# A change to a kernel

A Trainium2 kernel in raw Bass for eight cores. Each change is traced through the code before it is run; then its result is given, and at the end why.

## The inputs

From the reference program:

~~~python
D_MODEL = 1024
BATCH = 2
SEQ = 8192
DEPTH = 1
D_MIX = D_MODEL
CONF_WIDTH = D_MIX // 2
SCONV_WIDTH = D_MIX - CONF_WIDTH
CONF_KERNEL = 31
SCONV_KERNEL = 3
D_IN = 2 * CONF_WIDTH + 3 * SCONV_WIDTH
N_GROUPS = 4
EXPERTS_PER_GROUP = 4
N_EXPERTS = N_GROUPS * EXPERTS_PER_GROUP
TOP_K_IN_GROUP = 2
D_EXPERT = 256
D_PLE = 256
LN_EPS = 1e-5
ALPHA = (2.0 * DEPTH) ** 0.25
BETA = (8.0 * DEPTH) ** -0.25
def setup_inputs(seed: int = 0) -> dict:
    key = jax.random.key(seed)
    ks = jax.random.split(key, 32)
    f32 = jnp.float32
    nrm = lambda k, shape, s: jax.random.normal(k, shape, f32) * s
    L = DEPTH
    return {
        "x": nrm(ks[0], (BATCH, SEQ, D_MODEL), 1.0),
        "p": nrm(ks[1], (DEPTH, BATCH, SEQ, D_PLE), 1.0),
        "ln_in_g": 1.0 + nrm(ks[2], (D_MODEL,), 0.02),
        "ln_in_b": nrm(ks[3], (D_MODEL,), 0.02),
        "w_in": nrm(ks[4], (L, D_MODEL, D_IN), D_MODEL ** -0.5),
        "b_in": nrm(ks[5], (L, D_IN), 0.02),
        "conf_dw_w": nrm(ks[6], (L, CONF_KERNEL, CONF_WIDTH), CONF_KERNEL ** -0.5),
        "conf_dw_b": nrm(ks[7], (L, CONF_WIDTH), 0.02),
        "conf_ln_g": 1.0 + nrm(ks[8], (L, CONF_WIDTH), 0.02),
        "conf_ln_b": nrm(ks[9], (L, CONF_WIDTH), 0.02),
        "sc_w": nrm(ks[10], (L, SCONV_KERNEL, SCONV_WIDTH), SCONV_KERNEL ** -0.5),
        "sc_b": nrm(ks[11], (L, SCONV_WIDTH), 0.02),
        "w_out": nrm(ks[12], (L, D_MIX, D_MODEL), BETA * D_MIX ** -0.5),
        "b_out": nrm(ks[13], (L, D_MODEL), 0.02),
        "ln1_g": 1.0 + nrm(ks[14], (L, D_MODEL), 0.02),
        "ln1_b": nrm(ks[15], (L, D_MODEL), 0.02),
        "w_rg": nrm(ks[16], (L, D_MODEL, N_GROUPS), D_MODEL ** -0.5),
        "b_rg": nrm(ks[17], (L, N_GROUPS), 0.01),
        "w_re": nrm(ks[18], (L, D_MODEL, N_EXPERTS), D_MODEL ** -0.5),
        "b_re": nrm(ks[19], (L, N_EXPERTS), 0.01),
        "w_gate": nrm(ks[20], (L, N_EXPERTS, D_MODEL, D_EXPERT), D_MODEL ** -0.5),
        "w_up": nrm(ks[21], (L, N_EXPERTS, D_MODEL, D_EXPERT), D_MODEL ** -0.5),
        "w_down": nrm(ks[22], (L, N_EXPERTS, D_EXPERT, D_MODEL), BETA * D_EXPERT ** -0.5),
        "w_pg": nrm(ks[23], (L, D_MODEL, D_MODEL), D_MODEL ** -0.5),
        "b_pg": nrm(ks[24], (L, D_MODEL), 0.02),
        "w_pp": nrm(ks[25], (L, D_PLE, D_MODEL), BETA * D_PLE ** -0.5),
        "ln2_g": 1.0 + nrm(ks[26], (L, D_MODEL), 0.02),
        "ln2_b": nrm(ks[27], (L, D_MODEL), 0.02),
    }
~~~

## The kernel

This version passes the check below. Parts that the changes do not touch are left out, as marked.

~~~python
import contextlib
import numpy as np
import concourse.bass as bass
import concourse.mybir as mybir
from concourse.bass_utils import run_bass_kernel_spmd
F32 = mybir.dt.float32
I32 = mybir.dt.int32
BF16 = mybir.dt.bfloat16
AF = mybir.ActivationFunctionType
ALU = mybir.AluOpType
AX = mybir.AxisListType
NCORES = 8
SBUF0 = 16512
SBUF_SIZE = 212800
NT = 2048
HALO = 32
D = 1024
DIN = 2560
NE = 16
DE = 256
DPLE = 256
NSLOT = 128
NCLASS = 24
EPS = 1e-5
ALPHA = 2.0 ** 0.25
BIG = 1.0e30
PP_BIN = 0
PP_LNG = 20
PP_LNB = 28
PP_DWW = 36
PP_DWB = 160
PP_CLG = 164
PP_CLB = 168
PP_SCW = 172
PP_SCB = 184
PP_MASK = 188
PP_N = 189
R_LNIG, R_LNIB, R_L1G, R_L1B, R_L2G, R_L2B, R_BOUT, R_BPG, R_CDB = [i * 1024 for i in range(9)]
class SemBook:
    def __init__(self, nc, stack):
        self.nc = nc
        self.stack = stack
        self.by_name = {}
    def __call__(self, name):
        if name not in self.by_name:
            self.by_name[name] = self.nc.alloc_semaphore(name="s_" + name)
        return self.by_name[name]
class Turn:
    def __init__(self, sem):
        self.eng = None
        self.sem = sem
        self.n = 0
    def on(self, eng):
        self.eng = eng
        return self
    def step(self, ins):
        ins.then_inc(self.sem, 1)
        self.n += 1
    def sync(self):
        if self.n:
            self.eng.wait_ge(self.sem, self.n)
class Area:
    def __init__(self, nc, start, end):
        self.nc = nc
        self.at = SBUF0 + start
        self.end = SBUF0 + end
    def __call__(self, name, shape, dtype):
        size = 2 if dtype == BF16 else 4
        for n in shape[1:]:
            size *= n
        t = self.nc.alloc_sbuf_tensor_at(name, shape, dtype, offset=self.at)
        self.at += (size + 31) // 32 * 32
        assert self.at <= self.end, (name, self.at - SBUF0)
        return t
def build_nc():
    nc = bass.Bass("TRN2", target_bir_lowering=False)
    dt_in = lambda n, s: nc.dram_tensor(n, s, F32, kind="ExternalInput").ap()
# ... lines 78 to 94 left out
    out = nc.dram_tensor("out", [NT, D], F32, kind="ExternalOutput").ap()
    x1_dram = nc.dram_tensor("x1_spill", [NT, D], F32).ap()
    xh_dram = nc.dram_tensor("xh_spill", [NT + NSLOT, D], BF16).ap()
    y_dram = nc.dram_tensor("y_spill", [NT, D], F32).ap()
    flags_dram = nc.dram_tensor("flags_spill", [1, 16], I32).ap()
# ... lines 100 to 104 left out
    with contextlib.ExitStack() as st:
        sm = SemBook(nc, st)
        dve_in_order = Turn(sm("dve_in_order"))
        banks = [st.enter_context(nc.psum_tensor("pb%d" % i, [128, 512], F32)) for i in range(8)]
        def bkb(i):
            return banks[i][:].bitcast(BF16)
        keep = Area(nc, 0, 12288)
        idf = keep("idf", [128, 128], F32)
        idb = keep("idb", [128, 128], BF16)
        ones_b = keep("ones_b", [128, 128], BF16)
        pps = keep("pps", [128, PP_N], F32)
        brow_b = keep("brow_b", [1, 1024], BF16)
        brow_hl = keep("brow_hl", [33, 1024], BF16)
        mv_in = keep("mv_in", [128, 17, 2], F32)
        rs_in = keep("rs_in", [128, 17], F32)
        idx = keep("idx", [128, 28], I32)
        wts = keep("wts", [128, 28, 4], F32)
        comb = keep("comb", [128, 16, 4, 4], F32)
        scr = keep("scr", [1, 64], F32)
        idxf = keep("idxf", [128, 28], F32)
        bits = keep("bits", [128, 8], F32)
        bits_i = keep("bits_i", [128, 1], I32)
        hot_at = keep.at - SBUF0
        hot = keep("hot", [128, 4, 128], F32)
        hoto = keep("hoto", [128, 4, 128], F32)
        def ppc(c, n=1):
            return pps[:, c:c + n]
        slabs = Area(nc, 12288, 63488)
        xt4 = slabs("xt4", [128, 4, 1024], F32)
        xnT = [slabs("xnT0", [128, 8, 512], BF16)]
        wslab = [slabs("wslab%d" % i, [128, 8, 384], BF16) for i in range(3)]
        xnT.append(slabs("xnT1", [128, 8, 512], BF16))
        wob = Area(nc, 63488, 79872)("wob", [128, 8, 1024], BF16)
        wt = Area(nc, 79872, 116736)("wt", [128, 32, 16, 9, 4], BF16)
        NRES = 5
        one = Area(nc, 116736, SBUF_SIZE)
        res = [one("res%d" % i, [128, 1024], F32) for i in range(NRES)]
        taps_at = Area(nc, 79872, 92160)
        res3 = [taps_at("resb%d" % i, [128, 1024], F32) for i in range(3)]
        cvo = one("cvo", [128, 4, 512], F32)
        bc_cb = one("bc_cb", [128, 512], F32)
        catA = one("catA", [128, 4, 512], BF16)
        catS = [one("catS%d" % i, [128, 4, 512], BF16) for i in range(2)]
        bc_ag = one("bc_ag", [128, 1024], F32)
        bc_g1 = one("bc_g1", [128, 1024], F32)
        bc_b1 = one("bc_b1", [128, 1024], F32)
        xTf = one("xTf", [128, 8, 128], F32)
        sv = [one("sv%d" % i, [128, 512], F32) for i in range(3)]
        tc = one("tc", [128, 4, 128], F32)
        cv = one("cv", [128, 2, 4, 129], F32)
        cvh = one("cvh", [128, 4, 4], F32)
        xhb = [one("xhb%d" % i, [128, 1024], BF16) for i in range(2)]
        G = one("G", [128, 16, 136], BF16)
        gl = [one("gl%d" % i, [128, 4, 136], BF16) for i in range(4)]
        xnTh = one("xnTh", [128, 8, 32], BF16)
        sth = one("sth", [128, 5, 2, 6], F32)
        htmp = [one("htmp%d" % i, [128, 32], F32) for i in range(4)]
        cst4 = one("cst4", [128, 4, 6], F32)
        cmv = one("cmv", [128, 4, 2], F32)
        crs = one("crs", [128, 4], F32)
        wr_sb = one("wr_sb", [128, 8, 20], F32)
        br_sb = one("br_sb", [128, 20], F32)
        tri_b = one("tri_b", [128, 128], BF16)
        cst_sb = one("cst_sb", [128, 149], F32)
        iota = cst_sb[:, 0:128]
        slotc = cst_sb[:, 144:145]
        prio = cst_sb[:, 145:149].unsqueeze(1).to_broadcast([128, 4, 4])
        lg = [one("lg%d" % i, [128, 4, 20], F32) for i in range(2)]
        st1 = one("st1", [128, 4, 2, 6], F32)
        mv1 = one("mv1", [128, 16, 2], F32)
        rs1 = one("rs1", [128, 16], F32)
        s4 = [one("s4_%d" % i, [128, 4], F32) for i in range(12)]
        s16 = [one("s16_%d" % i, [128, 4, 4], F32) for i in range(10)]
        sel16 = one("sel16", [128, 4, 4, 4], F32)
        oh6 = one("oh6", [128, 4, 6], F32)
        oh24 = one("oh24", [128, 4, NCLASS], BF16)
        oho = one("oho", [128, 4, 4], BF16)
        carry = [one("carry%d" % i, [128, NCLASS], BF16) for i in range(5)]
        carryo = [one("carryo%d" % i, [128, 4], BF16) for i in range(5)]
        red24 = one("red24", [128, NCLASS], F32)
        red4 = one("red4", [128, 4], F32)
        rk24 = one("rk24", [128, 4, NCLASS], F32)
        val5 = one("val5", [128, 4, 5], F32)
        mvt = one("mvt", [128, 4, 28, 5], F32)
        mvo = one("mvo", [128, 4, 28, 5], F32)
        start_ = Area(nc, 116736, 116736 + NRES * 4096)
        wk = start_("wk", [128, 576], F32)
        mask32 = start_("mask32", [128, 32], F32)
        wkb = start_("wkb", [128, 576], BF16)
        tri_f = start_("tri_f", [128, 128], F32)
        zrow = start_("zrow", [128, 1024], BF16)
        xth = start_("xth", [32, 1024], F32)
        brow_f = start_("brow_f", [33, 1024], F32)
        brow_f2 = start_("brow_f2", [33, 1024], F32)
        wt_taps = wt[:].rearrange("p j r m s -> p j (r m s)")
        xcb = [xt4[:, j, :].bitcast(BF16).rearrange("p (h d) -> p h d", h=2)[:, :, 0:512] for j in range(4)]
        xcbh = xth[:, :].bitcast(BF16).rearrange("p (h d) -> p h d", h=2)[:, :, 0:512]
        two = lambda a: a.rearrange("p (h d) -> p h d", h=2)
        chunk = lambda a, dc: a[:, dc // 4, dc % 4 * 128:dc % 4 * 128 + 128]
        hs = [slice(0, 512), slice(512, 1024)]
        gmax, m1, m2_, pm, e21, gsum, gp, w1, w2, rk, ovf, rk2 = s4
        eq, ohg, dg, exg, le, oh1, oh2, ohs, wv, tmp16 = s16
        bc4 = lambda a: a[:].unsqueeze(2).to_broadcast([128, 4, 4])
        NSLOTS = 43
        def res_of(g):
            return res[g % NRES] if g < 13 else res3[g - 13]
        def at_ct(p):
            return 8 * p + 7
        def at_out(g):
            return 8 * (g // 4) + 8 + g % 4
        def at_ln1(g):
            return 8 * (g // 4) + 12 + g % 4 if g < 12 else at_out(g) + 1
        def at_xt(g):
            return at_ln1(g) + 1
        def at_logit(g):
            return at_ln1(g) + 2
        def at_top(p):
            return (19, 27, 36, 39)[p]
        def tiles_at(k, slot_of, n=16):
            return [g for g in range(n) if slot_of(g) == k]
        def nproj(sl):
            return 2 if sl < 4 else 3
        use_order = [("xh",)] + [("x", 0, dc) for dc in range(8)]
        for k in range(NSLOTS):
            tt, sl = divmod(k, 8)
            if tt < 4:
                use_order += [("pj", tt, sl, c) for c in range(nproj(sl))]
            if tt == 0:
                use_order.append(("halo", sl))
            use_order += [("ct", p, i) for p in tiles_at(k, at_ct, 4) for i in range(4)]
            use_order += [("o", g, h) for g in tiles_at(k, at_out) for h in range(2)]
            if tt < 4 and sl in (4, 5):
                use_order += [("cv", tt, 2 * (sl - 4)), ("cv", tt, 2 * (sl - 4) + 1)]
            if tt < 3 and sl == 7:
                use_order += [("x", tt + 1, dc) for dc in range(8)]
            use_order += [("lg", g) for g in tiles_at(k, at_logit)]
            use_order += [("xt", g, h) for g in tiles_at(k, at_xt) for h in range(2)]
            use_order += [("rank", p) for p in range(4) if at_top(p) + 1 == k]
            use_order += [("rank2", p) for p in range(4) if at_top(p) + 2 == k]
        use_order.append(("counts",))
        USE = {key: n for n, key in enumerate(use_order)}
        def bank_of(*key):
            return banks[USE[key] % 7]
        def free_sem(*key):
            return sm("bank_free%d" % (USE[key] % 7))
        def slab_cols(sl):
            return (sl * 256, 256) if sl < 4 else (1024 + (sl - 4) * 384, 384)
        def rows_of(dram, g, first=0):
            r0 = first + 512 * (g // 4)
            return dram[r0:r0 + 512, :].rearrange("(u q) d -> q u d", q=4)[g % 4]
        wslot = []
        for base, i0, n in ((12288, 0, 4), (79872, 4, 3), (116736, 7, 5)):
            area = Area(nc, base, base + n * 12288)
            wslot += [(area("wgu%d" % i, [128, 8, 512], BF16), area("wd%d" % i, [128, 2, D], BF16)) for i in range(i0, i0 + n)]
        gu_half = lambda e_, h: w_gu[e_, :, 8 * DE * h:8 * DE * h + 8 * DE].rearrange("p (dc f) -> p dc f", dc=4)
        def load_expert(eng, e_, part):
            wgu, wd = wslot[e_ % 12]
            if part == 0:
                eng.dma_start(out=wgu[:, 0:4, :], in_=gu_half(e_, 0)).then_inc(
                    sm("w_exp%d" % (e_ % 12)), 16)
            elif part == 1:
                eng.dma_start(out=wgu[:, 4:8, :], in_=gu_half(e_, 1)).then_inc(
                    sm("w_exp%d" % (e_ % 12)), 16)
            else:
                eng.dma_start(out=wd[:], in_=w_down[e_].rearrange("p (fc d) -> p fc d", fc=2)).then_inc(
                    sm("w_exp%d" % (e_ % 12)), 16)
        def mixer_sync(eng):
            def full(*key):
                eng.wait_ge(sm("bank_full"), USE[key] + 1)
            for q in range(4):
                eng.dma_start(out=xth[8 * q:8 * q + 8, :],
                              in_=xs[0:HALO, :].rearrange("(u q) d -> q u d", q=4)[q]).then_inc(sm("xh_in"), 16)
            for j in range(4):
                eng.dma_start(out=xt4[:, j, :], in_=rows_of(xs, j, HALO)).then_inc(sm("rows_in%d" % j), 16)
                if j == 1:
                    eng.dma_start(out=wk[:], in_=wrow).then_inc(sm("wk_in"), 16)
                    eng.dma_start(out=mask32[:], in_=mask).then_inc(sm("wk_in"), 16)
            eng.dma_start(out=idf[:], in_=ident).then_inc(sm("ident_in"), 16)
            eng.dma_start(out=pps[:], in_=pp).then_inc(sm("pps_in"), 16)
            eng.dma_start(out=bc_cb[:], in_=rows[:, R_CDB:R_CDB + 512].partition_broadcast(128)).then_inc(sm("bc_cb_in"), 16)
            for part in (0, 32):
                eng.dma_start(out=brow_f[part:part + 1, :], in_=rows[:, R_BOUT:R_BOUT + 1024]).then_inc(sm("b_const_in"), 16)
                eng.dma_start(out=brow_f2[part:part + 1, :], in_=rows[:, R_LNIB:R_LNIB + 1024]).then_inc(sm("b_const_in"), 16)
            eng.dma_start(out=tri_f[:], in_=tri).then_inc(sm("b_const_in"), 16)
            for k in range(NSLOTS):
                tt, sl = divmod(k, 8)
                if tt < 3 and sl == 0:
                    full("x", tt, 7)
                    for j in range(4):
                        eng.dma_start(out=xt4[:, j, :], in_=rows_of(xs, 4 * (tt + 1) + j, HALO)).then_inc(
                            sm("rows_in%d" % j), 16)
                if tt < 4 and sl < 4:
                    eng.wait_ge(sm("glu_done"), 4 * tt + sl + 1)
                    if tt >= 1:
                        full("cv", tt - 1, sl)
                    for r_ in range(4):
                        eng.dma_start(out=G[:, 4 * sl + r_, :], in_=gl[sl][32 * r_:32 * r_ + 32, :, :]).then_inc(
                            sm("G_in%d" % sl), 16)
                if k == 4:
                    eng.dma_start(out=bc_ag[:], in_=rows[:, R_LNIG:R_LNIG + 1024].partition_broadcast(128)).then_inc(sm("ag_in"), 16)
                    eng.dma_start(out=cst_sb[:], in_=cst).then_inc(sm("l1_const_in"), 16)
                    eng.dma_start(out=wr_sb[:], in_=w_r_v).then_inc(sm("l1_const_in"), 16)
                if k == 8:
                    eng.dma_start(out=bc_g1[:], in_=rows[:, R_L1G:R_L1G + 1024].partition_broadcast(128)).then_inc(sm("l1_const_in"), 16)
                    eng.dma_start(out=bc_b1[:], in_=rows[:, R_L1B:R_L1B + 1024].partition_broadcast(128)).then_inc(sm("l1_const_in"), 16)
                    eng.dma_start(out=br_sb[:], in_=b_r.partition_broadcast(128)).then_inc(sm("l1_const_in"), 16)
                if k == 4:
                    eng.wait_ge(sm("zrow_done"), 1)
                    eng.dma_start(out=xh_dram[NT:NT + NSLOT, :], in_=zrow[:]).then_inc(sm("zrow_out"), 16)
                for g in tiles_at(k + 3, at_out):
                    if g == 0:
                        eng.wait_ge(sm("zrow_out"), 16)
                        eng.wait_ge(sm("wt_done"), 1)
                        eng.wait_ge(sm("brow_done"), 1)
                        eng.wait_ge(sm("tri_done"), 1)
                    if g == 13:
                        full("cv", 3, 3)
                    if NRES <= g < 13:
                        eng.wait_ge(sm("x1_out%d" % (g % NRES)), 16 * (g // NRES))
                        eng.wait_ge(sm("xhb_done"), g - NRES + 1)
                        full("xt", g - NRES, 1)
                    eng.dma_start(out=res_of(g)[:], in_=rows_of(xs, g, HALO)).then_inc(sm("res_in%d" % (g % NRES)), 16)
                for g in tiles_at(k, at_ln1):
                    eng.wait_ge(sm("x1_done"), g + 1)
                    eng.dma_start(out=rows_of(x1_dram, g), in_=res_of(g)[:]).then_inc(sm("x1_out%d" % (g % NRES)), 16)
            eng.wait_ge(sm("bits_done"), 1)
            eng.dma_start(out=flags_dram[0:1, 0:1], in_=bits_i[0:1, 0:1]).then_inc(sm("flags_out"), 16)
        def mixer_tensor(eng):
            def bank(*key):
                n = USE[key]
                if n >= 7:
                    eng.wait_ge(sm("bank_free%d" % (n % 7)), n // 7)
                return banks[n % 7]
            def transposes(tt):
                for j in range(4):
                    eng.wait_ge(sm("xcb_done"), 4 * tt + j + 1)
                for dc in range(8):
                    b = bank("x", tt, dc)[:].bitcast(BF16)
                    for j in range(4):
                        i_ = eng.transpose(b[:, j * 128:(j + 1) * 128], chunk(xcb[j], dc), idb[:])
                    i_.then_inc(sm("bank_full"), 1)
            eng.wait_ge(sm("idb_done"), 1)
            eng.wait_ge(sm("xcbh_done"), 1)
            b = bank("xh")[:].bitcast(BF16)
            for dc in range(8):
                i_ = eng.transpose(b[:, dc * 32:(dc + 1) * 32], chunk(xcbh, dc), idb[0:32, 0:32])
            i_.then_inc(sm("bank_full"), 1)
            transposes(0)
            for k in range(NSLOTS):
                tt, sl = divmod(k, 8)
                if tt < 4:
                    ws = wslab[k % 3]
                    eng.wait_ge(sm("w_in%d" % (k % 3)), 16 * (k // 3 + 1))
                    for c in range(nproj(sl)):
                        b = bank("pj", tt, sl, c)
                        for dc in range(8):
                            if sl == 0 and c == 0:
                                if tt == 0:
                                    eng.wait_ge(sm("xnT_odd" if dc % 2 else "xnT_done"), dc // 2 + 1)
                                else:
                                    eng.wait_ge(sm("xnT_done"), 8 * tt - 4 + dc + 1)
                            i_ = eng.matmul(b[:, :], ws[:, dc, c * 128:(c + 1) * 128], xnT[tt % 2][:, dc, :],
                                            start=dc == 0, stop=dc == 7)
                        i_.then_inc(sm("bank_full"), 1)
                if tt == 0:
                    if sl == 0:
                        eng.wait_ge(sm("xnTh_done"), 1)
                    b = bank("halo", sl)
                    for c in range(2):
                        for dc in range(8):
                            i_ = eng.matmul(b[:, c * 32:(c + 1) * 32], ws[:, dc, c * 128:(c + 1) * 128], xnTh[:, dc, :],
                                            start=dc == 0, stop=dc == 7)
                    i_.then_inc(sm("bank_full"), 1)
                for p in tiles_at(k, at_ct, 4):
                    eng.wait_ge(sm("c_norm"), 4 * p + 4)
                    for i in range(4):
                        b = bank("ct", p, i)
                        for s in range(4):
                            i_ = eng.transpose(b[:, s * 128:(s + 1) * 128], cvo[:, s, i * 128:(i + 1) * 128], idf[:])
                        i_.then_inc(sm("bank_full"), 1)
                for g in tiles_at(k, at_out):
                    p, q = divmod(g, 4)
                    qc = slice(q * 128, (q + 1) * 128)
                    if g == 0:
                        eng.wait_ge(sm("wob_in"), 32)
                        eng.wait_ge(sm("brow_done"), 1)
                    if q == 0:
                        for i in range(4):
                            n = USE["ct", p, i]
                            eng.wait_ge(sm("bank_free%d" % (n % 7)), n // 7 + 1)
                        eng.wait_ge(sm("short_done"), 4 * p + 4)
                    for h in range(2):
                        b = bank("o", g, h)
                        for c in range(4):
                            eng.matmul(b[:, :], catS[p % 2][:, c, qc], wob[:, 4 + c, hs[h]], start=c == 0, stop=False)
                        for c in range(4):
                            eng.matmul(b[:, :], catA[:, c, qc], wob[:, c, hs[h]], start=False, stop=False)
                        eng.matmul(b[:, :], ones_b[0:33, :], brow_hl[:, hs[h]], start=False, stop=True).then_inc(
                            sm("bank_full"), 1)
                if tt < 4 and sl in (4, 5):
                    for i in (2 * (sl - 4), 2 * (sl - 4) + 1):
                        eng.wait_ge(sm("G_in%d" % i), 64 * (tt + 1))
                        if tt == 0 and i == 0:
                            eng.wait_ge(sm("wt_done"), 1)
                        b = bank("cv", tt, i)
                        for r_ in range(4):
                            for m in range(9):
                                i_ = eng.matmul(b[:, r_ * 128:(r_ + 1) * 128].rearrange("p (j s) -> p j s", s=4), G[:, 4 * i + r_, 8 - m:136 - m],
                                                wt[:, :, 4 * i + r_, m, :], start=m == 0, stop=m == 8)
                        i_.then_inc(sm("bank_full"), 1)
                if tt < 3 and sl == 7:
                    transposes(tt + 1)
                for g in tiles_at(k, at_logit):
                    n = USE["xt", g, 1]
                    eng.wait_ge(sm("bank_free%d" % (USE["xt", g, 0] % 7)), USE["xt", g, 0] // 7 + 1)
                    eng.wait_ge(sm("bank_free%d" % (n % 7)), n // 7 + 1)
                    if g == 0:
                        eng.wait_ge(sm("l1_const_in"), 80)
                    b = bank("lg", g)
                    for dc in range(8):
                        i_ = eng.matmul(b[:, 0:20], xTf[:, dc, :], wr_sb[:, dc, :], start=dc == 0, stop=dc == 7)
                    i_.then_inc(sm("bank_full"), 1)
                for g in tiles_at(k, at_xt):
                    eng.wait_ge(sm("x1_done"), g + 1)
                    for h in range(2):
                        b = bank("xt", g, h)
                        for dc in range(4):
                            i_ = eng.transpose(b[:, dc * 128:(dc + 1) * 128],
                                               res_of(g)[:, (4 * h + dc) * 128:(4 * h + dc + 1) * 128], idf[:])
                        i_.then_inc(sm("bank_full"), 1)
                for p in range(4):
                    if at_top(p) + 1 == k:
                        eng.wait_ge(sm("oh_done"), p + 1)
                        b = bank("rank", p)
                        for j in range(4):
                            o = b[:, j * NCLASS:(j + 1) * NCLASS]
                            eng.matmul(o, tri_b[:], oh24[:, j, :], start=True, stop=False)
                            for j2 in range(j):
                                eng.matmul(o, ones_b[:], oh24[:, j2, :], start=False, stop=False)
                            i_ = eng.matmul(o, ones_b[:], carry[p][:], start=False, stop=True)
                        i_.then_inc(sm("bank_full"), 1)
                    if at_top(p) + 2 == k:
                        eng.wait_ge(sm("oho_done"), p + 1)
                        b = bank("rank2", p)
                        for j in range(4):
                            o = b[:, j * 4:(j + 1) * 4]
                            eng.matmul(o, tri_b[:], oho[:, j, :], start=True, stop=False)
                            for j2 in range(j):
                                eng.matmul(o, ones_b[:], oho[:, j2, :], start=False, stop=False)
                            i_ = eng.matmul(o, ones_b[:], carryo[p][:], start=False, stop=True)
                        i_.then_inc(sm("bank_full"), 1)
                    if at_top(p) + 3 == k:
                        eng.wait_ge(sm("hoto_done"), p + 1)
                        for j in range(4):
                            eng.matmul(banks[7][:, 0:140], hot[:, j, :], mvt[:, j, :, :].rearrange("p c v -> p (c v)"),
                                       start=p == 0 and j == 0, stop=False)
                            i_ = eng.matmul(banks[7][:, 0:140], hoto[:, j, :], mvo[:, j, :, :].rearrange("p c v -> p (c v)"),
                                            start=False, stop=p == 3 and j == 3)
                        i_.then_inc(sm("table_done"), 1)
            eng.wait_ge(sm("oho_done"), 5)
            eng.matmul(bank("counts")[:, 0:4], ones_b[:], carryo[4][:], start=True, stop=True).then_inc(sm("bank_full"), 1)
        def mixer_scalar(eng):
            def full(*key):
                eng.wait_ge(sm("bank_full"), USE[key] + 1)
            def evacuate(tt):
                if tt >= 2:
                    full("pj", tt - 2, 7, 2)
                for dc in range(0, 8, 2 if tt == 0 else 1):
                    full("x", tt, dc)
                    i_ = eng.activation(xnT[tt % 2][:, dc, :], bank_of("x", tt, dc)[:].bitcast(BF16)[:, 0:512], AF.Identity,
                                        bias=ppc(PP_LNB + dc), scale=ppc(PP_LNG + dc))
                    i_.then_inc(free_sem("x", tt, dc), 1)
                    n = USE["x", tt, dc]
                    eng.wait_ge(sm("bank_free%d" % (n % 7)), n // 7 + 1)
                    eng.sem_inc(sm("xnT_done"), 1)
            eng.wait_ge(sm("xh_stats"), 1)
            eng.activation(rs_in[0:32, 16:17], mv_in[0:32, 16, 1:2], AF.Sqrt, bias=EPS, scale=1.0).then_inc(sm("xh_std"), 1)
            eng.wait_ge(sm("x_stats"), 4)
            eng.activation(rs_in[:, 0:4], mv_in[:, 0:4, 1], AF.Sqrt, bias=EPS, scale=1.0).then_inc(sm("x_std"), 1)
            eng.wait_ge(sm("pps_in"), 16)
            full("xh")
            for dc in range(8):
                i_ = eng.activation(xnTh[:, dc, :], bank_of("xh")[:].bitcast(BF16)[:, dc * 32:(dc + 1) * 32], AF.Identity,
                                    bias=ppc(PP_LNB + dc), scale=ppc(PP_LNG + dc))
            i_.then_inc(free_sem("xh"), 1)
            eng.wait_ge(free_sem("xh"), 1)
            eng.sem_inc(sm("xnTh_done"), 1)
            evacuate(0)
            for k in range(NSLOTS):
                tt, sl = divmod(k, 8)
                if tt < 4:
                    n = 8 * tt + sl
                    i = sl % 4
                    if n >= 3:
                        eng.wait_ge(sm("sv_done"), n - 2)
                    full("pj", tt, sl, 1)
                    if sl < 4:
                        eng.activation(sv[n % 3][:], bank_of("pj", tt, sl, 1)[:], AF.Sigmoid, bias=ppc(PP_BIN + 2 * i + 1),
                                       scale=1.0).then_inc(free_sem("pj", tt, sl, 1), 1)
                    else:
                        eng.activation(sv[n % 3][:], bank_of("pj", tt, sl, 1)[:], AF.Identity,
                                       bias=ppc(PP_BIN + 8 + 3 * i + 1), scale=1.0).then_inc(free_sem("pj", tt, sl, 1), 1)
                if tt == 0:
                    full("halo", sl)
                    if sl < 4:
                        if i >= 1:
                            eng.wait_ge(sm("glu_h1"), i)
                        eng.activation(htmp[0][:], bank_of("halo", sl)[:, 32:64], AF.Sigmoid, bias=ppc(PP_BIN + 2 * i + 1),
                                       scale=1.0).then_inc(sm("halo_sig"), 1)
                    else:
                        if i >= 1:
                            eng.wait_ge(sm("cv_h1"), i)
                        eng.activation(htmp[2][:], bank_of("halo", sl)[:, 32:64], AF.Identity, bias=ppc(PP_BIN + 8 + 3 * i + 1),
                                       scale=1.0).then_inc(sm("halo_v"), 1)
                for p in tiles_at(k, at_ct, 4):
                    if p >= 1:
                        full("o", 4 * p - 1, 1)
                    for i in range(4):
                        full("ct", p, i)
                        eng.activation(catA[:, i, :], bank_of("ct", p, i)[:], AF.Silu, bias=ppc(PP_CLB + i),
                                       scale=ppc(PP_CLG + i)).then_inc(free_sem("ct", p, i), 1)
                for p in tiles_at(k, at_top, 4):
                    eng.wait_ge(sm("dg_done"), p + 1)
                    eng.activation(exg[:], dg[:], AF.Exp, bias=0.0, scale=1.0).then_inc(sm("exg_done"), 1)
                    eng.wait_ge(sm("e21_in"), p + 1)
                    eng.activation(e21[:], e21[:], AF.Exp, bias=0.0, scale=1.0).then_inc(sm("e21_done"), 1)
                if sl == 4 and 1 <= tt <= 3:
                    g0 = 4 * (tt - 1)
                    eng.wait_ge(sm("mv1_done"), g0 + 4)
                    eng.activation(rs1[:, g0:g0 + 4], mv1[:, g0:g0 + 4, 1], AF.Sqrt, bias=EPS, scale=1.0).then_inc(sm("std1_done"), 4)
                for g in tiles_at(k, at_out):
                    if g >= 12:
                        eng.wait_ge(sm("mv1_done"), g + 1)
                        eng.activation(rs1[:, g:g + 1], mv1[:, g, 1:2], AF.Sqrt, bias=EPS, scale=1.0).then_inc(sm("std1_done"), 1)
                if sl == 5 and tt < 3:
                    g0 = 4 * (tt + 1)
                    eng.wait_ge(sm("x_stats"), g0 + 4)
                    eng.activation(rs_in[:, g0:g0 + 4], mv_in[:, g0:g0 + 4, 1], AF.Sqrt, bias=EPS, scale=1.0).then_inc(sm("x_std"), 1)
                if sl == 6 and tt < 4:
                    eng.wait_ge(sm("c_mv"), 4 * (tt + 1))
                    if tt >= 1:
                        eng.wait_ge(sm("c_norm"), 4 * tt)
                    eng.activation(crs[:], cmv[:, :, 1], AF.Sqrt, bias=EPS, scale=1.0).then_inc(sm("c_std"), 1)
                if sl == 7 and tt < 3:
                    evacuate(tt + 1)
                for g in tiles_at(k, at_xt):
                    if g >= 1:
                        full("lg", g - 1)
                    for h in range(2):
                        full("xt", g, h)
                        eng.copy(xTf[:, 4 * h:4 * h + 4, :], bank_of("xt", g, h)[:].rearrange("p (c t) -> p c t", c=4)).then_inc(
                            free_sem("xt", g, h), 1)
                    eng.wait_ge(sm("x1_done"), g + 1)
                    if g >= 2:
                        eng.wait_ge(sm("xh_out%d" % (g % 2)), 16 * (g // 2))
                    eng.copy(xhb[g % 2][:], res_of(g)[:]).then_inc(sm("xhb_done"), 1)
                    eng.wait_ge(sm("xhb_done"), g + 1)
                    eng.dma_start(out=rows_of(xh_dram, g), in_=xhb[g % 2][:]).then_inc(sm("xh_out%d" % (g % 2)), 16)
        def mixer_vector(eng):
            own = dve_in_order.on(eng)
            def seq(ins):
                own.step(ins)
                own.sync()
            def full(*key):
                eng.wait_ge(sm("bank_full"), USE[key] + 1)
            def freed(*key):
                n = USE[key]
                eng.wait_ge(sm("bank_free%d" % (n % 7)), n // 7 + 1)
            def x_stats(tt, j):
                g = tt * 4 + j
                eng.wait_ge(sm("rows_in%d" % j), 16 * (tt + 1))
                eng.bn_stats(sth[:, j, 0, :], xt4[:, j, 0:512])
                seq(eng.bn_stats(sth[:, j, 1, :], xt4[:, j, 512:1024]))
                eng.bn_aggr(mv_in[:, g, :], sth[:, j, :, :]).then_inc(sm("x_stats"), 1)
            def x_norm(tt):
                g0 = tt * 4
                eng.wait_ge(sm("x_std"), tt + 1)
                seq(eng.reciprocal(rs_in[:, g0:g0 + 4], rs_in[:, g0:g0 + 4]))
                for j in range(4):
                    g = g0 + j
                    eng.tensor_scalar(xcb[j], two(xt4[:, j, :]), mv_in[:, g, 0:1], rs_in[:, g:g + 1],
                                      ALU.subtract, ALU.mult).then_inc(sm("xcb_done"), 1)
            def taps(o, cv_, w, t_):
                return eng.scalar_tensor_tensor(o, cv_, ppc(w), t_, ALU.mult, ALU.add)
            quad = lambda a: a.rearrange("p (q u) -> p q u", q=4)
            eng.wait_ge(sm("xh_in"), 64)
            eng.bn_stats(sth[0:32, 4, 0, :], xth[:, 0:512])
            seq(eng.bn_stats(sth[0:32, 4, 1, :], xth[:, 512:1024]))
            eng.bn_aggr(mv_in[0:32, 16, :], sth[0:32, 4, :, :]).then_inc(sm("xh_stats"), 1)
            for j in range(4):
                x_stats(0, j)
            eng.wait_ge(sm("ident_in"), 16)
            eng.tensor_copy(idb[:], idf[:]).then_inc(sm("idb_done"), 1)
            eng.wait_ge(sm("xh_std"), 1)
            seq(eng.reciprocal(rs_in[0:32, 16:17], rs_in[0:32, 16:17]))
            eng.tensor_scalar(xcbh, two(xth[:, :]), mv_in[0:32, 16, 0:1], rs_in[0:32, 16:17], ALU.subtract,
                              ALU.mult).then_inc(sm("xcbh_done"), 1)
            x_norm(0)
            for dc in range(1, 8, 2):
                full("x", 0, dc)
                if dc == 1:
                    eng.wait_ge(sm("pps_in"), 16)
                eng.tensor_scalar(xnT[0][:, dc, :], bank_of("x", 0, dc)[:].bitcast(BF16)[:, 0:512], ppc(PP_LNG + dc),
                                  ppc(PP_LNB + dc), ALU.mult, ALU.add).then_inc(free_sem("x", 0, dc), 1)
                freed("x", 0, dc)
                eng.sem_inc(sm("xnT_odd"), 1)
            eng.memset(ones_b[:], 1.0)
            eng.wait_ge(sm("wk_in"), 32)
            seq(eng.tensor_copy(wkb[:], wk[:]))
            for j in range(32):
                i_ = eng.tensor_scalar(wt_taps[:, j, :], wkb[:], mask32[:, j:j + 1], None, ALU.mult)
            i_.then_inc(sm("wt_done"), 1)
            eng.wait_ge(sm("zeros_done"), 1)
            for k in range(NSLOTS):
                tt, sl = divmod(k, 8)
                for g in tiles_at(k - 1, at_logit):
                    full("lg", g)
                    own.step(eng.tensor_tensor(lg[(g // 4) % 2][:, g % 4, :], bank_of("lg", g)[:, 0:20], br_sb[:], ALU.add))
                    own.sync()
                    eng.sem_inc(free_sem("lg", g), 1)
                for p in tiles_at(k, at_ct, 4):
                    eng.wait_ge(sm("c_std"), p + 1)
                    seq(eng.reciprocal(crs[:], crs[:]))
                    for s in range(4):
                        eng.tensor_scalar(cvo[:, s, :], cvo[:, s, :], cmv[:, s, 0:1], crs[:, s:s + 1], ALU.subtract,
                                          ALU.mult).then_inc(sm("c_norm"), 1)
                if tt < 4 and sl < 4:
                    i = sl
                    freed("pj", tt, sl, 1)
                    if tt >= 1:
                        eng.wait_ge(sm("G_in%d" % i), 64 * tt)
                        seq(eng.tensor_copy(gl[i][:, :, 0:8], gl[i][:, :, 128:136]))
                    full("pj", tt, sl, 0)
                    eng.scalar_tensor_tensor(gl[i][:, :, 8:136], quad(bank_of("pj", tt, sl, 0)[:]), ppc(PP_BIN + 2 * i),
                                             quad(sv[k % 3][:]), ALU.add, ALU.mult).then_inc(free_sem("pj", tt, sl, 0), 1)
                    freed("pj", tt, sl, 0)
                    eng.sem_inc(sm("sv_done"), 1)
                    if tt > 0:
                        eng.sem_inc(sm("glu_done"), 1)
                    else:
                        eng.wait_ge(sm("halo_sig"), i + 1)
                        eng.scalar_tensor_tensor(htmp[1][:], bank_of("halo", sl)[:, 0:32], ppc(PP_BIN + 2 * i), htmp[0][:],
                                                 ALU.add, ALU.mult).then_inc(free_sem("halo", sl), 1)
                        freed("halo", sl)
                        eng.sem_inc(sm("glu_h1"), 1)
                        eng.tensor_scalar(gl[i][:, :, 0:8], quad(htmp[1][:]), ppc(PP_MASK), None, ALU.mult,
                                          ALU.bypass).then_inc(sm("glu_done"), 1)
                        eng.wait_ge(sm("glu_done"), i + 1)
                if tt < 4 and sl >= 4:
                    i = sl - 4
                    n = 4 * tt + i
                    cb_ = PP_BIN + 8 + 3 * i
                    w0 = PP_SCW + i * 3
                    freed("pj", tt, sl, 1)
                    full("pj", tt, sl, 0)
                    eng.scalar_tensor_tensor(cv[:, i % 2, :, 1:129], quad(bank_of("pj", tt, sl, 0)[:]), ppc(cb_),
                                             quad(sv[k % 3][:]), ALU.add, ALU.mult).then_inc(free_sem("pj", tt, sl, 0), 1)
                    freed("pj", tt, sl, 0)
                    eng.sem_inc(sm("sv_done"), 1)
                    if tt == 0:
                        eng.wait_ge(sm("halo_v"), i + 1)
                        eng.scalar_tensor_tensor(htmp[3][:], bank_of("halo", sl)[:, 0:32], ppc(cb_), htmp[2][:], ALU.add,
                                                 ALU.mult).then_inc(free_sem("halo", sl), 1)
                        freed("halo", sl)
                        eng.sem_inc(sm("cv_h1"), 1)
                        seq(eng.tensor_scalar(cvh[:, i, :], quad(htmp[3][:])[:, :, 7], ppc(PP_MASK), None, ALU.mult,
                                              ALU.bypass))
                    own.step(eng.tensor_copy(cv[:, i % 2, :, 0], cvh[:, i, :]))
                    seq(eng.tensor_scalar(tc[:], cv[:, i % 2, :, 1:129], ppc(w0 + 2), ppc(PP_SCB + i), ALU.mult, ALU.add))
                    taps(tc[:, 1:4, :], cv[:, i % 2, 0:3, 1:129], w0 + 1, tc[:, 1:4, :])
                    seq(taps(tc[:, 0, :], cv[:, i % 2, 3, 0:128], w0 + 1, tc[:, 0, :]))
                    taps(tc[:, 2:4, :], cv[:, i % 2, 0:2, 1:129], w0, tc[:, 2:4, :])
                    seq(taps(tc[:, 0:2, :], cv[:, i % 2, 2:4, 0:128], w0, tc[:, 0:2, :]))
                    if tt < 3:
# ... lines 679 to 853 left out
            def full(*key):
                eng.wait_ge(sm("bank_full"), USE[key] + 1)
            def load_slab(s):
                c0, ncol = slab_cols(s % 8)
                if s >= 3:
                    b_ = s - 3
                    full("pj", b_ // 8, b_ % 8, nproj(b_ % 8) - 1)
                    if b_ < 8:
                        full("halo", b_)
                eng.dma_start(out=wslab[s % 3][:, :, 0:ncol], in_=w_in_v[:, :, c0:c0 + ncol]).then_inc(
                    sm("w_in%d" % (s % 3)), 16)
# ... lines 865 to 910 left out
        NYB = 3
# ... lines 912 to 914 left out
        PAIRS = [(a, b) for a in range(4) for b in range(a + 1, 4)]
        def expert_of(u):
            return 4 * (u // 12) + PAIRS[(u // 2) % 6][u % 2]
        def y_banks(i):
            return banks[4 + 2 * (i % 2)], banks[5 + 2 * (i % 2)]
        OV_PE, OV_ACT, OV_DVE = 13, 6, 9
        FB_PE, FB_ACT, FB_DVE = 49, 18, 33
        def load_flags(eng, name):
            eng.wait_ge(sm("flags_out"), 16)
            r = eng.alloc_register("fl_" + name)
            eng.reg_load(r, flags_dram[0:1, 0:1])
            return eng.snap(r)
        def experts_tensor(eng):
            def x_tr(i):
                eng.wait_ge(sm("xg_in%d" % (i % 4)), 16 * (i // 4 + 1))
                if i >= 1:
                    eng.wait_ge(sm("xT_done"), i)
                for dc in range(8):
                    i_ = eng.transpose(bkb(0)[:, dc * 128:(dc + 1) * 128], xg[i % 4][:, dc * 128:(dc + 1) * 128], idb[:])
                i_.then_inc(sm("xg_tr"), 1)
            def gate_up(u):
                e_ = expert_of(u)
                eng.wait_ge(sm("w_exp%d" % (e_ % 12)), 48 * (e_ // 12 + 1))
                eng.wait_ge(sm("xT_done"), u // 2 + 1)
                if u >= 2:
                    eng.wait_ge(sm("hid_done"), u - 1)
                if u >= 12 and u % 12 < 2:
                    eng.wait_ge(sm("ov_dve"), OV_DVE * (u // 12))
                for dc in range(8):
                    i_ = eng.matmul(banks[1 + u % 2][:, :], xT[(u // 2) % 2][:, dc, :], wslot[e_ % 12][0][:, dc, :],
                                    start=dc == 0, stop=dc == 7)
                i_.then_inc(sm("gu_done"), 1)
            def h_tr(u):
                eng.wait_ge(sm("hid_done"), u + 1)
                if u >= 1:
                    eng.wait_ge(sm("hT_done"), u)
                for fc in range(2):
                    i_ = eng.transpose(bkb(3)[:, fc * 128:(fc + 1) * 128], hid[u % 2][:, fc * 128:(fc + 1) * 128], idb[:])
                i_.then_inc(sm("h_tr"), 1)
# ... lines 954 to 970 left out
                def ov_gate_up(k):
                    e_ = 4 * g + k
                    if k >= 2:
                        eng.wait_ge(sm("ov_dve"), OV_DVE * g + 2 * (k - 2) + 1)
                    for dc in range(8):
                        i_ = eng.matmul(banks[1 + k % 2][:, :], xTo[:, dc, :], wslot[e_ % 12][0][:, dc, :], start=dc == 0, stop=dc == 7)
                    i_.then_inc(sm("ov_pe"), 1)
# ... lines 978 to 1066 left out
            def x_copy(i):
                eng.wait_ge(sm("xg_tr"), i + 1)
                if i >= 2:
                    eng.wait_ge(sm("gu_done"), 2 * i - 2)
                eng.copy(xT[i % 2][:], bkb(0).rearrange("p (c t) -> p c t", c=8)).then_inc(sm("xT_done"), 1)
            def y_copy(i):
                eng.wait_ge(sm("down_done"), 2 * i + 2)
                if i >= NYB:
                    eng.wait_ge(sm("y_out%d" % (i % NYB)), 16 * (i // NYB))
                eng.copy(yb[i % NYB][:, 0:512], y_banks(i)[0][:]).then_inc(sm("y0_done"), 1)
# ... lines 1077 to 1131 left out
            def h_copy(u):
                eng.wait_ge(sm("h_tr"), u + 1)
                if u >= 2:
                    eng.wait_ge(sm("down_done"), u - 1)
                eng.tensor_copy(hT[u % 2][:], bkb(3)[:, 0:256].rearrange("p (c t) -> p c t", c=2)).then_inc(sm("hT_done"), 1)
            def y_copy(i):
                eng.wait_ge(sm("down_done"), 2 * i + 2)
                if i >= NYB:
                    eng.wait_ge(sm("y_out%d" % (i % NYB)), 16 * (i // NYB))
                eng.tensor_copy(yb[i % NYB][:, 512:1024], y_banks(i)[1][:]).then_inc(sm("y1_done"), 1)
# ... lines 1142 to 1199 left out
            def gather(i):
                if i >= 4:
                    eng.wait_ge(sm("xg_tr"), i - 3)
                eng.indirect_dma_start(out=xg[i % 4][:, :], out_offset=None, in_=xh_dram[:, :],
                                       in_offset=bass.IndirectOffsetOnAxis(ap=idx[:, i:i + 1], axis=0)).then_inc(
                                           sm("xg_in%d" % (i % 4)), 16)
            def gather_over(g):
                if g >= 1:
                    eng.wait_ge(sm("ov_pe"), OV_PE * g)
                eng.indirect_dma_start(out=xgo[:, :], out_offset=None, in_=xh_dram[:, :],
                                       in_offset=bass.IndirectOffsetOnAxis(ap=idx[:, 24 + g:25 + g], axis=0)).then_inc(
                                           sm("xgo_in"), 16)
            def scatter(i):
                eng.wait_ge(sm("y0_done"), i + 1)
                eng.wait_ge(sm("y1_done"), i + 1)
                eng.indirect_dma_start(out=y_dram[:, :], out_offset=bass.IndirectOffsetOnAxis(ap=idx[:, i:i + 1], axis=0),
                                       in_=yb[i % NYB][:, :], in_offset=None, bounds_check=NT - 1,
                                       oob_is_err=False).then_inc(sm("y_out%d" % (i % NYB)), 16)
            def scatter_over(g):
                eng.wait_ge(sm("ov_act"), OV_ACT * (g + 1))
                eng.wait_ge(sm("ov_dve"), OV_DVE * (g + 1))
                eng.indirect_dma_start(out=y_dram[:, :],
                                       out_offset=bass.IndirectOffsetOnAxis(ap=idx[:, 24 + g:25 + g], axis=0),
                                       in_=ybo[:, :], in_offset=None, bounds_check=NT - 1, oob_is_err=False).then_inc(sm("yo_out"), 16)
            def weights(i):
                lots = [2, 2] + [2, 1] * 4 + [1, 2, 2, 2, 2, 2, 2]
                first = sum(lots[:i])
                for n in range(first, min(first + (lots[i] if i < 17 else 0), 27)):
                    e_ = (4, 8, 9, 10, 11, 12, 13, 14, 15)[n // 3]
                    if e_ == 12 and n % 3 == 0:
                        eng.wait_ge(sm("down_done"), 12)
                        eng.wait_ge(sm("ov_pe"), OV_PE)
                    load_expert(eng, e_, n % 3)
# ... lines 1233 to 1270 left out
                def load_again(n):
                    e_ = n % 16
                    wgu, wd = wslot[n % 2]
                    if n >= 2:
                        eng.wait_ge(sm("fb_pe"), FB_PE * ((n - 2) // 16) + 3 * ((n - 2) % 16) + 4)
                    eng.dma_start(out=wgu[:, 0:4, :], in_=gu_half(e_, 0)).then_inc(
                        sm("fb_w%d" % (n % 2)), 16)
                    eng.dma_start(out=wgu[:, 4:8, :], in_=gu_half(e_, 1)).then_inc(
                        sm("fb_w%d" % (n % 2)), 16)
                    eng.dma_start(out=wd[:], in_=w_down[e_].rearrange("p (fc d) -> p fc d", fc=2)).then_inc(
                        sm("fb_w%d" % (n % 2)), 16)
# ... lines 1282 to 1300 left out
        NPP = 12
# ... lines 1302 to 1318 left out
        TURNS = 16 + 13
        def tile_of(turn, late_):
            g = turn - late_
            return g if 0 <= g < 16 else None
        R_, RB, TR, RT, MM, GP, SUM, NM, SQ, OB = 1, 2, 3, 4, 5, 6, 6, 7, 8, 12
        def pp_bank(u):
            return banks[u % 6] if u < 2 * NPP else banks[4 + u % 2]
# ... lines 1326 to 1347 left out
        def last_gpsimd(eng):
            for g in range(4):
                eng.wait_ge(sm("ob_done"), g + 1)
                eng.dma_start(out=out[g * 128:(g + 1) * 128, :], in_=yr[g][:, :]).then_inc(sm("out_done%d" % g), 16)
            for g in range(4):
                eng.wait_ge(sm("out_done%d" % g), 16)
# ... lines 1354 to 1509 left out
            def _(eng):
                mixer_sync(eng)
                last_sync(eng)
            @block.tensor
            def _(eng):
                mixer_tensor(eng)
                experts_tensor(eng)
                last_tensor(eng)
            @block.scalar
            def _(eng):
                mixer_scalar(eng)
                experts_scalar(eng)
                last_scalar(eng)
            @block.vector
            def _(eng):
                mixer_vector(eng)
                experts_vector(eng)
                last_vector(eng)
            @block.gpsimd
            def _(eng):
                mixer_gpsimd(eng)
                experts_gpsimd(eng)
                last_gpsimd(eng)
    return nc
_NC_CACHE = {}
# ... lines 1535 to 1606 left out
def kernel(**inputs):
    if "nc" not in _NC_CACHE:
        _NC_CACHE["nc"] = build_nc()
    nc = _NC_CACHE["nc"]
    maps = _prep_inputs(inputs)
    res = run_bass_kernel_spmd(nc, maps, core_ids=list(range(NCORES)))
    outs = [np.asarray(r["out"], dtype=np.float32) for r in res.results]
    full = np.stack(outs, axis=0).reshape(2, 4 * NT, D)
    return full
~~~

## The check

Each version is built for the chip and then run in the instruction-level simulator with its race detector on. The run must end, and the outputs must be finite and agree with the reference within bounds. A version can fail by a data race, a semaphore race, a deadlock, NaN or inf, wrong values, a read of memory that it has not written, or a refusal by the build. The simulator fills memory that was never written with NaN and refuses most reads of bytes that still belong to an earlier tile.

## Change 1, to the kernel above

~~~diff
--- before.py
+++ after.py
@@ -235,7 +235,7 @@
             use_order += [("o", g, h) for g in tiles_at(k, at_out) for h in range(2)]
             if tt < 4 and sl in (4, 5):
                 use_order += [("cv", tt, 2 * (sl - 4)), ("cv", tt, 2 * (sl - 4) + 1)]
-            if tt < 3 and sl == 7:
+            if tt < 3 and sl == 6:
                 use_order += [("x", tt + 1, dc) for dc in range(8)]
             use_order += [("lg", g) for g in tiles_at(k, at_logit)]
             use_order += [("xt", g, h) for g in tiles_at(k, at_xt) for h in range(2)]
@@ -412,7 +412,7 @@
                                 i_ = eng.matmul(b[:, r_ * 128:(r_ + 1) * 128].rearrange("p (j s) -> p j s", s=4), G[:, 4 * i + r_, 8 - m:136 - m],
                                                 wt[:, :, 4 * i + r_, m, :], start=m == 0, stop=m == 8)
                         i_.then_inc(sm("bank_full"), 1)
-                if tt < 3 and sl == 7:
+                if tt < 3 and sl == 6:
                     transposes(tt + 1)
                 for g in tiles_at(k, at_logit):
                     n = USE["xt", g, 1]
@@ -545,7 +545,7 @@
                     if tt >= 1:
                         eng.wait_ge(sm("c_norm"), 4 * tt)
                     eng.activation(crs[:], cmv[:, :, 1], AF.Sqrt, bias=EPS, scale=1.0).then_inc(sm("c_std"), 1)
-                if sl == 7 and tt < 3:
+                if sl == 6 and tt < 3:
                     evacuate(tt + 1)
                 for g in tiles_at(k, at_xt):
                     if g >= 1:
~~~

### Trace

1. The hunks, in order.
- `use_order`: `("x", tt+1, dc)` moves from slot 7 to slot 6 of tt 0, 1, 2. This renumbers `USE`, hence banks 0 to 6, the `bank_free` counts and the `bank_full` thresholds.
- `mixer_tensor`: `transposes(tt + 1)` moves to slot 6; it reads `xcb`, `idb` and waits on `xcb_done`.
- `mixer_scalar`: `evacuate(tt + 1)` moves to slot 6; it writes `xnT[(tt+1)%2]`, frees banks and raises `xnT_done`.

2. Does the PE fill banks in the order of `USE`? In slot 6 the list is pj, halo (tt 0), x, lg, xt. The PE code runs pj, halo, (ct and o have no slot 6 entry), cv (slots 4 and 5 only), transposes, logits, xt. For k=6: three pj, halo, eight x. For k=14: three pj, eight x, lg 0, xt 1 twice. For k=22 the hot-table matmuls come after these and use bank 7 only. The orders agree, so each `full` threshold names its own group.

3. Can eight x groups pass through seven banks? At k=6 the seven uses before x0 are halo5, cv2, cv3, pj6 a, b, c, halo6. So x0 takes halo5's bank, x1 and x2 those of cv2 and cv3, x3 to x5 those of pj6, x6 halo6's, and x7 x0's. Scalar frees x0 in slot 6 through `free_sem("x", tt, dc)` while the PE goes on. The remaining releases belong to Vector or Scalar work of slots 5 and 6.
The printed order shows that the convolution consumer must finish by Vector slot 6: Scalar slot 6 waits `c_mv` for `4 * (tt + 1)`, and Vector slot 7 waits `freed("pj", tt, sl, 1)`, which Scalar supplies only in slot 7. A later producer would have stopped the passing version too. The recycling is consistent.

4. Do the banks after the move close? At k=14/15 the sequence is x0..x7, lg0, xt1a, xt1b, pj15 a, b, c, ct0..ct3, lg1, xt2a, xt2b. pj15a reuses x4, freed by `evacuate`; ct1 reuses lg0, which Vector releases at the start of slot 15, before `c_norm`. At k=16, pj a and b reuse ct0 and ct1, o4 reuses ct2 and ct3, all freed by Scalar in slot 15. lg2 reuses lg1, freed at the start of Vector slot 16. At k=7/8, pj8a and pj8b reuse pj7b and pj7c. None asks for a release from behind itself in the printed code.

5. Is `xnT` overwritten while read? `evacuate(1)` at k=6 writes `xnT[1]`, while pj(0,7) reads `xnT[0]`. `evacuate(2)` at k=14 writes `xnT[0]` after `full("pj", 0, 7, 2)`. `evacuate(3)` at k=22 writes `xnT[1]` after `full("pj", 1, 7, 2)`. `bank_full` is raised by the last matmul itself, and the Trainium skill's PSUM page makes an engine-attached increment a completion signal. No race.

6. Is `xt4` reloaded too early? Sync loads tile tt+1 after `full("x", tt, 7)` in slot 0, and the next load after `full("x", tt+1, 7)` in slot 8(tt+1). Moving the transposes earlier only meets that count sooner. The reader at slot 0 still waits `xnT_done` for `8 * tt - 4 + dc + 1`: 5 to 12 for tt 1 (four from `evacuate(0)`, eight from `evacuate(1)`), 21 to 28 for tt 3. These are the totals produced.

7. Does Scalar meet a cycle in slot 6? Order: activation of pj(tt,6,1), halo, `c_std`, then `evacuate`, then xt. Vector's slot 7 `c_norm` waits `c_std`, which precedes the new wait. `full("lg", g - 1)` follows it, and the PE issues lg after x. These orders agree.

8. Who supplies `xcb_done`? `transposes(tt+1)` waits for up to `4 * (tt+1) + 4`, raised by `x_norm(tt+1)` on Vector. That call lies in the left-out part of `mixer_vector`. If it stood in Vector slot 7 after `freed("pj", tt, 7, 1)`, the PE in slot 6 would wait on Vector, Vector on Scalar slot 7, and Scalar on `full("x", ...)`: a deadlock. If it stands in Vector slot 6 or earlier, its input is ready: `x_std` is issued by Scalar in slot 5, and pj(tt,6) precedes the transposes on the PE. The printed pairing of `c_std` in slot 6 with its reciprocal in slot 7 suggests a one-slot lag, hence slot 6 for `x_norm`, but no printed line settles it.

9. Weighing: use order, banks, `xnT` and counts close. The riskiest new access is the PE's slot 6 read of `xcb`, guarded by `eng.wait_ge(sm("xcb_done"), 4 * tt + j + 1)`, so a race or stale value is excluded. The remaining danger is the deadlock of step 8, conditional on a hidden call. No printed line shows it, so the forecast is a pass, with deadlock as the alternative.

Verdict before the run: it passes the check (chance of passing: 69 in 100).

### Result

The version passed the check. It also gave the right result on a Trainium2 chip.

## Why change 1 passed

A near version deadlocked:

~~~text
DeadlockException: Deadlock detected!
simulate(): machine quiescent with 5 timeline(s) still parked — deadlock:
  Core 0: PE waits for ACT, ACT waits for PE.
  The program has branches, so an instruction said to be still to come may never run.
  Core 0: PE is stuck at I-1095 (EventSemaphore, just before kernel.py:344): s_bank_free2 (Sem151) is 5 and must be >= 6. ACT I-10134 (Activation, kernel.py:524) would add 1, but comes 10 instructions after I-10124, where ACT is stuck; 29 more instructions would add to it.
[cut]
~~~

From that version to this one:

~~~diff
--- before.py
+++ after.py
@@ -546,5 +546,5 @@
                         eng.wait_ge(sm("c_norm"), 4 * tt)
                     eng.activation(crs[:], cmv[:, :, 1], AF.Sqrt, bias=EPS, scale=1.0).then_inc(sm("c_std"), 1)
-                if sl == 7 and tt < 3:
+                if sl == 6 and tt < 3:
                     evacuate(tt + 1)
                 for g in tiles_at(k, at_xt):
~~~

The tightest place is the eighth transpose group, because eight "x" groups go through seven banks. Counting `use_order` with the new position, `("x", 1, 0)` is use 37 and `("x", 1, 7)` is use 44. Both fall in bank 2. In `bank`, the PE waits for `bank_free2` to reach 44 // 7 = 6 before group 7, and 37 // 7 = 5 was enough for group 0. The sixth increment is the release of group 0, made by Scalar in `evacuate(1)`.

The line `if sl == 6 and tt < 3:` above `evacuate(tt + 1)` puts that release before Scalar's slot 7, so Scalar needs nothing that the PE issues after group 7.

The near version moves the transposes but leaves `evacuate` in slot 7. Its message shows this: PE parked with `s_bank_free2` at 5, needing 6. ACT is stuck at I-10124, likely `full("pj", 0, 7, 1)`: that is use 46, which the PE issues after group 7. Counting ten printed Scalar instructions on from that wait gives the `catA` activation of `("ct", 0, 2)`, use 51, also bank 2, which fits I-10134. Group 0's own release comes later still. The deciding rule comes from the code's bank counts and the order of instructions on each engine, and the message confirms it.

The trace in hindsight. The forecast was right. Step 3 decided it: "x7 x0's" bank, with "Scalar frees x0 in slot 6"; the recount gives uses 37 and 44, both bank 2. Step 7 adds that Scalar meets nothing in slot 6 ahead of `evacuate` that waits for a later PE instruction.

Step 8 rested on left-out lines and guessed the place of `x_norm`. Its doubt is settled: the near run's PE reached the eighth group of `transposes(1)`, so `xcb_done` had reached 8 by then, and the pass covers the later tiles. Step 3's inference about the hidden convolution consumer is also borne out by the pass. Step 9 called the `xcb` read the riskiest access, though the near run shows that the reuse of x0's bank was the tighter one.

To carry over. When a producer of more groups than there are rotating banks is moved to an earlier slot, find the group that reuses the first group's bank. Check that the consumer's release of it comes before any wait of the consumer on work that the producer issues later.
